# A change to a kernel

A Trainium2 kernel in raw Bass. Each change is traced through the code before it is run; then its result is given, and at the end why.

## The inputs

From the reference program:

~~~python
D_MODEL = 1024
BATCH = 1
SEQ = 512
DEPTH = 2
DEC_BATCH = 8
DEC_SEQ = 1
PAST_LEN = 2048
PAGE_SIZE = 128
D_SSM = D_MODEL // 2
SSM_GROUP = 16
N_GROUPS = D_SSM // SSM_GROUP
SSM_N = 64
N_HEADS = 8
HEAD_DIM = 64
D_ATT = N_HEADS * HEAD_DIM
IDX_HEADS = 8
IDX_DIM = 64
INDEX_TOPK = 256
Q_BLOCK = 32
IDX_SCALE = IDX_DIM ** -0.5 * IDX_HEADS ** -0.5
ATT_SCALE = HEAD_DIM ** -0.5
D_FF = 2816
EPS = 1e-6
IN_WIDTHS = (D_SSM, D_ATT, D_ATT, D_ATT, IDX_HEADS * IDX_DIM, IDX_DIM, IDX_HEADS, D_MODEL, D_MODEL)
IN_WIDTH = sum(IN_WIDTHS)
kernel_name = "hybrid_s5_dsa_macaron_decode_step"
_gather_rows = jax.vmap(lambda rows, ids: rows[ids])
~~~

The reference program's inputs, by name, type and shape:

~~~text
x_prompt: float32 [1, 512, 1024]
x_sample: float32 [8, 1, 1024]
cache_k: float32 [2, 160, 128, 8, 64]
cache_v: float32 [2, 160, 128, 8, 64]
cache_idx_k: float32 [2, 160, 128, 64]
state_ssm_re: float32 [2, 8, 32, 64]
state_ssm_im: float32 [2, 8, 32, 64]
page_table: int32 [8, 16]
c_prompt: float32 [1, 1024]
c_sample: float32 [8, 1024]
mod_w: float32 [2, 1024, 9216]
mod_b: float32 [2, 9216]
norm_pre: float32 [2, 3, 1024]
norm_post: float32 [2, 3, 1024]
ffn1_in: float32 [2, 1024, 5632]
ffn1_out: float32 [2, 2816, 1024]
w_in: float32 [2, 1024, 4680]
ssm_log_dt: float32 [2, 32]
ssm_a_re: float32 [2, 32, 64]
ssm_a_im: float32 [2, 32, 64]
ssm_b_re: float32 [2, 32, 64, 16]
ssm_b_im: float32 [2, 32, 64, 16]
ssm_c_re: float32 [2, 32, 16, 64]
ssm_c_im: float32 [2, 32, 16, 64]
ssm_d: float32 [2, 512]
glu_w: float32 [2, 512, 1024]
glu_v: float32 [2, 512, 1024]
w_branch_attn: float32 [2, 512, 1024]
w_out: float32 [2, 1024, 1024]
ffn2_in: float32 [2, 1024, 5632]
ffn2_out: float32 [2, 2816, 1024]
~~~

## The kernel

This version passes the check below. Parts that the changes do not touch are left out, as marked.

~~~python
import concourse.bass as bass
import concourse.mybir as mybir
import numpy as np
FP32 = mybir.dt.float32
FP32R = mybir.dt.float32r
BF16 = mybir.dt.bfloat16
I32 = mybir.dt.int32
ALU = mybir.AluOpType
ACT = mybir.ActivationFunctionType
AX = mybir.AxisListType
P = 128
EPS = 1e-6
BIG = 1e30
CAUSAL_FILL = -3.0e38
TAKEN = -3.3e38
class Chain:
    def __init__(self, eng, sem):
        self.eng, self.sem, self.n, self.off = eng, sem, 0, None
    def __call__(self, ins):
        ins.then_inc(self.sem, 1)
        self.n += 1
        return ins
    def wait(self, back=0):
        self.eng.wait_ge(self.sem, self.n - back if self.off is None else self.off + (self.n - back))
    def step(self, ins):
        self(ins)
        self.wait()
    def rolled(self, trips, per, body, first=0):
        n0 = self.n
        if trips - first > 1:
            with self.eng.Fori(first, trips - 1) as i:
                self.off = (i - first) * per if first else i * per
                body(i)
                assert self.n == n0 + per, (self.n - n0, per)
            self.off = None
            self.n = n0 + (trips - 1 - first) * per
        n1 = self.n
        body(trips - 1)
        assert self.n == n1 + per, (self.n - n1, per)
class Chunk:
    def __init__(self, base, shift, elems, before, in_place=False):
        self.before = before
        self.slot, self.shift, self.elems, self.base, self.in_place = base % 4, shift, elems, base, in_place
    def number(self, plus=0):
        return self.base + plus if self.shift is None else self.shift + (self.base + plus)
    def arrivals(self):
        n = 16 * (self.base // 4 + 1) + self.before
        return n if self.shift is None else self.shift * 4 + n
def build(nc, io, dims):
    (L, T, DEC, DM, DFF, DSSM, GC, NG, NS, H, HD, IH, IDX, PAST, PAGE, NPHYS, TOPK_P, TOPK_S) = dims
    KD = DM // P
    TOK = T + DEC
    HALF = TOK // 2
    TT = T // P
    NC = 1 + DEC
    FT = DFF // P
    FH = [(FT // 4 + 1) * 2, FT - (FT // 4 + 1) * 2]
    NPG = PAST // PAGE
    GP = NG // 2
    DA = H * HD
    HPAD = TOK
    W_U, W_Q, W_V, W_QI = 0, DSSM, DSSM + 2 * DA, DSSM + 3 * DA
    W_KI = W_QI + IH * IDX
    KIW = IDX + IH
    W_GA = W_KI + KIW
# ... lines 66 to 72 stand in the diff
        def __init__(self, phase, trips, first_tile, group=None, of_layer=0, mods_before=0, opening='stage', rate=1):
            self.phase, self.trips, self.first_tile, self.opening = phase, trips, first_tile, opening
            self.group, self.of_layer, self.mods_before, self.rate = group, of_layer, mods_before, rate
    def gate_phases(l):
# ... lines 77 to 84 stand in the diff
            ffn1 = ([Gates('f1i0', 1, 0), Gates('f1j0', n0 - 1, 2, ahead, l, mods, 'after plain')],
                    [Gates('f1i1', left, 0, ahead + n0 - 1, l, mods + n0 - 1),
                     Gates('f1j1', n1 - left, 2 * left, opening='after mods')])
        if l < L - 1:
            mods = FIRST_BESIDE + l * GROUPS
            ffn2 = ([Gates('f2i0', 1, 0), Gates('f2j0', n0 - 1, 2, 0, l + 1, mods, 'after plain')],
                    [Gates('f2i1', n1, 0, n0 - 1, l + 1, mods + n0 - 1)])
        else:
            ffn2 = ([Gates('f2i0', n0, 0)], [Gates('f2i1', n1, 0)])
        return {1: ffn1, 2: ffn2}
    def mods_added(l):
        return 1 + FIRST_BESIDE + l * GROUPS
    OUT_PAIRS = (1, 0, 2, 3)
    def in_phases(segments):
        return [(s.phase, 4 * s.trips, BLK, 2 * s.trips, 2 * s.trips) for s in segments]
    plans = []
    c = a = d = 0
    for l in range(L):
        phases, evicts_a, evicts_d = {}, {}, {}
        segments = gate_phases(l)
        for name, chunks, elems, ea, ed in (
                [('mod', 0, BLK, MOD_PAIRS, MOD_PAIRS)] * (l == 0) +
                in_phases(segments[1][0]) + [('f1o0', 16, FH[0] // 2 * P, 8, 0)] +
                in_phases(segments[1][1]) + [('f1o1', 16, FH[1] // 2 * P, 0, 8),
                ('qi', 4, BLK, 4, 0), ('ki', 1, KD * KIW, 1, 0), ('u', 4, BLK, 4, 0), ('gates', 16, BLK, 16, 0),
                ('qk', 8, BLK, 8, 0), ('v', 4, BLK, 5, 0),
                ('glu', 16, 4 * P, 0, 0), ('br', 8, 4 * P, 0, 8), ('wo', 8, BLK, 8, 0)] +
                in_phases(segments[2][0]) + [('f2o0', 16, FH[0] // 2 * P, 8, 0)] +
                in_phases(segments[2][1]) + [('f2o1', 16, FH[1] // 2 * P, 0, 8)]):
            phases[name] = (c, chunks, elems)
            evicts_a[name], evicts_d[name] = a, d
            c, a, d = c + chunks, a + ea, d + ed
        plans.append((phases, evicts_a, evicts_d, segments))
    CHUNKS = c
    q_hold = nc.dram_tensor("q_hold", (DEC, DA), FP32, kind="Internal").ap()
    x_hold = nc.dram_tensor("x_hold", (P, KD * TOK), FP32, kind="Internal").ap()
    sizes = [e for plan in plans for (_, n, e) in plan[0].values() for _ in range(n)]
    def in_place(base):
        return any(plan[0]['qi'][0] <= base < plan[0]['f2i0'][0] for plan in plans)
    def sb(name, shape, dt=FP32):
        return nc.alloc_sbuf_tensor(name, shape, dt)
    x_at = (nc.sbuf_base + 31) // 32 * 32
    if x_at > nc.sbuf_base:
        nc.alloc_sbuf_tensor("align", [P, x_at - nc.sbuf_base], mybir.dt.uint8)
    xT = sb("xT", [P, KD, TOK])
    h_at = (nc.sbuf_base + 31) // 32 * 32
    h_hi = nc.alloc_sbuf_tensor("h_hi", [P, KD, HPAD], FP32R)
    l_at = (nc.sbuf_base + 31) // 32 * 32
    h_lo = nc.alloc_sbuf_tensor("h_lo", [P, KD, HPAD], FP32R)
    modT = sb("modT", [P, 72, NC])
    vecT = sb("vecT", [P, 124])
    preA = sb("preA", [P, 3, KD, NC])
    postG = sb("postG", [P, 3, KD, NC])
    c_st = sb("c_st", [P, 4, P], FP32R)
    c32 = sb("c32", [P, KD, 32])
    ident = sb("ident", [P, P])
    ones = sb("ones", [P, P])
    halves_sel = sb("halves_sel", [P, 2 * NC])
    samesample = sb("samesample", [P, P])
    before = sb("before", [P, P])
    steps = sb("steps", [P, P])
    pT_at = (nc.sbuf_base + 31) // 32 * 32
    pT = sb("pT", [P, 2, T])
    spread = sb("spread", [DEC, P])
    owner = sb("owner", [P, DEC])
    lastpage = sb("lastpage", [P, 1])
    parity = sb("parity", [P, 2])
    ident32 = sb("ident32", [P, 2 * GC])
    r_s = sb("r_s", [P, DEC])
    R_s = sb("R_s", [P, DEC])
    small = sb("small", [P, DEC])
    std = sb("std", [P, TT + 1])
    r_tok = sb("r_tok", [P, TT + 1])
    R_tok = sb("R_tok", [P, TT + 1])
    t_tok = sb("t_tok", [P, TT + 1])
    ssq = sb("ssq", [P, TT + 1])
    hs = sb("hs", [P, 3, KD, DEC])
    eps = sb("eps", [P, 1])
    pages = sb("pages", [P, 2], I32)
    pagef = sb("pagef", [P, 2])
# ... lines 165 to 553 left out
    def split_here(phase, i):
        return not (phase in ('f1i0', 'f2i0') and type(i) is int and i == 0)
# ... lines 556 to 566 left out
    def layer(l):
# ... lines 568 to 575 left out
        def chunk(name, j, i=0, stride=0):
            base = phases[name][0] + j
            if type(i) is int:
# ... lines 579 to 581 left out
        def rows_of(name, k0, nk, col, width, lds=lds):
            return W[name][lds, k0 * P if type(k0) is int else 0:(k0 + nk) * P if type(k0) is int else nk * P,
# ... lines 584 to 588 left out
        class parts:
            def sync(sp):
# ... lines 591 to 605 left out
                def mod_load(s, i, m, j):
                    sp.wait_ge(mod_used, i * (4 * s.rate) + (OPENED + 4 * (s.mods_before + m) + j - 3))
                    sp.dma_start(mod_stage[j][:].rearrange("p (k n) -> p k n", k=2),
                                 rows_of('mod_w', 2 * j, 2, i * (512 * s.rate) + (s.group + m) * 512, 512, bass.ds(s.of_layer, 1)))\
                        .then_inc(mod_full[j], 16)
                def ffn_in(s, name, f0):
                    phase = s.phase
                    def pair(i):
                        for j in range(4):
                            load(chunk(phase, j, i, 4),
                                 rows_of(name, 0, KD, (j % 2) * DFF + (f0 + s.first_tile + i * 2 + j // 2) * P, P))
                            if s.group is not None:
                                if type(i) is int and i == j == 0 and phase in ('f1j0', 'f2j0'):
                                    sp.wait_ge(h_lo_ready, (N + (1 if phase == 'f1j0' else 3)) * KD)
                                if s.rate == 1:
# ... lines 621 to 624 left out
                        if type(i) is int and i == 0 and phase == 'f2j0':
# ... lines 626 to 744 left out
            def scalar(act):
# ... lines 746 to 789 left out
                if l == 0:
                    for g in range(MOD_PAIRS):
                        mod_pair(g)
                    split(chunk('f1i0', 0))
                    split(chunk('f1i0', 1))
# ... lines 795 to 809 left out
                def ffn_in(s):
                    phase = s.phase
                    ea, ed = evicts_a[phase], evicts_d[phase]
                    def body(i):
                        for m in range(2):
# ... lines 815 to 824 left out
                            if s.group is not None and (m == 1 or s.rate == 2):
                                n = m if s.rate == 2 else 0
                                act.wait_ge(mod_used, i * (4 * s.rate) + (OPENED + 4 * (s.mods_before + n) + 4))
                                act.wait_ge(rows_turned, i * s.rate + (MOD_PAIRS + s.mods_before + n))
                                nc.scalar.activation(modrow[:], PS[:, 3, 0, 0:256], ACT.Copy).then_inc(rows_copied, 1)
                        if type(i) is int and i == 0 and phase == 'f2j0':
# ... lines 831 to 858 left out
                if l == 0:
                    split(chunk('f1i0', 2))
                    y_std(0)
                else:
                    y_std(N)
                    split(chunk('f1i0', 2))
# ... lines 865 to 1131 left out
            def tensor(pe):
# ... lines 1133 to 1137 left out
                def mod_rows(s, i, m, j):
                    pe.wait_ge(mod_full[j], i * (16 * s.rate) + 16 * (OPENED // OPEN + s.mods_before + m + 1))
# ... lines 1140 to 1241 left out
                def ffn_in(s, j=None):
# ... lines 1243 to 1245 left out
                    if s.opening != 'after plain':
                        pe.wait_ge(ev_d, ed)
                    def turn_beside(i, m=0):
                        pe.wait_ge(mod_added, i * s.rate + (s.mods_before + m))
                        if i is s.trips:
                            kept_running(PS[:, 3, 1, :], 3)
                        pe.wait_ge(rows_copied, i * s.rate + (s.mods_before + m))
# ... lines 1253 to 1255 left out
                    def body(i, h_waits=None):
                        if h_waits is not None:
                            tiles_together((0, 1, 2), [chunk(phase, q, i, 4) for q in range(3)], (h_hi, h_lo), h_waits)
                        for m in range(2):
                            for gu in range(2):
# ... lines 1261 to 1265 left out
                                elif m == gu == 0 and beside:
                                    if not (type(i) is int and i == 0):
                                        pe.wait_ge(ev_d, i * 2 + ed)
                                    pair = 0
                                else:
# ... lines 1271 to 1273 left out
                                    if pair == 3 and type(i) is int and s.opening == 'after mods':
# ... lines 1275 to 1277 left out
                                if m == gu == 0 and type(i) is int:
                                    evicted(phase)
                                if gu == 0 and beside and (m and s.rate == 2 or not m and not (type(i) is int and i == 0)):
                                    turn_beside(i, m)
                                if gu == 1 and beside and (m or s.rate == 2):
                                    for j in range(4):
                                        mod_rows(s, i, m if s.rate == 2 else 0, j)
                    if j is not None:
                        pe.wait_ge(hs_ready, j + 1)
                    def trip(i):
                        body(i, KD * j if j is not None and type(i) is int else None)
                        if type(i) is int and phase == 'f2j0':
# ... lines 1290 to 1294 left out
                def ffn_out(phase, n, adds, mods):
# ... lines 1296 to 1299 left out
                    with pe.Fori(0, 2) as i:
                        for u in range(4):
                            if u:
                                evicted(phase)
                            if u == 2 and mods is not None:
                                pe.wait_ge(mod_added, mods + 1)
# ... lines 1306 to 1308 left out
                def ffn(which, j):
                    for half in range(2):
                        for s in segments[which][half]:
                            ffn_in(s, j if s.phase in ('f1i0', 'f2i0') else None)
# ... lines 1313 to 1320 left out
                else:
                    evicted('f1i0')
# ... lines 1323 to 1709 left out
            def vector(dve):
# ... lines 1711 to 1736 left out
                if l == 0:
                    for g in range(MOD_PAIRS):
                        pair_added(g)
                    split(chunk('f1i0', 0))
                    split(chunk('f1i0', 1))
                    dve.wait_ge(ev_d, MOD_PAIRS)
                    dve.sem_inc(mod_added, 1)
                    scales(0, post=False)
                def clear_sum():
                    own.step(nc.vector.memset(ssum[:], 0.0))
                def add_square(n):
                    dve.wait_ge(sq_ready, n + 1)
                    if n:
                        dve.wait_ge(sq_added, n)
                    nc.vector.tensor_tensor(ssum[:], ssum[:], sq[:, n % 2, :], ALU.add).then_inc(sq_added, 1)
                def clear_gated_sums(acc):
                    own.step(nc.vector.memset(acc[:], 0.0))
                def gated_sums(j, m, acc):
                    n = j * KD + m
                    dst, x, y = tmpn[:, m % 2], xT[:, m], yT[:, m]
                    own(nc.vector.scalar_tensor_tensor(dst[:, 0:T], y[:, 0:T], postG[:, j % 3, m, 0:1], x[:, 0:T], ALU.mult, ALU.mult))
                    own.step(nc.vector.tensor_tensor(small[:], y[:, T:TOK], postG[:, j % 3, m, 1:NC], ALU.mult))
                    own(nc.vector.tensor_tensor(dst[:, T:TOK], small[:], x[:, T:TOK], ALU.mult))
                    own(nc.vector.tensor_tensor(hf[:, m % 2, T:TOK], small[:], small[:], ALU.mult))
                    if m < KD - 1:
                        add_square(n + KD)
                    own.wait()
                    if n:
                        dve.wait_ge(xg_added, n)
                    nc.vector.tensor_tensor(acc[:, 0], acc[:, 0], dst, ALU.add).then_inc(xg_added, 1)
                    if n:
                        dve.wait_ge(gsq_added, n)
                    dve.wait_ge(gsq_ready, n + 1)
                    nc.vector.tensor_tensor(acc[:, 1], acc[:, 1], hf[:, m % 2], ALU.add).then_inc(gsq_added, 1)
                r_wide, R_wide = PS[:, 3, 0, :], PS[:, 3, 1, :]
                def y_roots(n):
                    dve.wait_ge(std_ready, 2 * n)
                    nc.vector.reciprocal(r_tok[:], std[:]).then_inc(root_ready, 1)
                def x_roots(j):
                    dve.wait_ge(root_ready, 2 * j + 2)
                    dve.wait_ge(sums_ready, j + 2)
                    xg, gg = PS[:, 0, 1, 0:TT + 1], PS[:, 1, 0, 0:TT + 1]
                    own.step(nc.vector.tensor_tensor(t_tok[:], r_tok[:], gg, ALU.mult))
                    own.step(nc.vector.scalar_tensor_tensor(t_tok[:], xg, 2.0, t_tok[:], ALU.mult, ALU.add))
                    own.step(nc.vector.tensor_tensor(t_tok[:], t_tok[:], r_tok[:], ALU.mult))
                    nc.vector.scalar_tensor_tensor(ssq[:], t_tok[:], 1.0 / DM, ssq[:], ALU.mult, ALU.add).then_inc(ssq_ready, 1)
                    dve.wait_ge(std_ready, 2 * j + 3)
                    nc.vector.reciprocal(R_tok[:], std[:]).then_inc(root_ready, 1)
                def stepped(j, k):
                    own.step(nc.vector.scalar_tensor_tensor(tmpn[:, k % 2, 0:T], yT[:, k, 0:T], postG[:, j % 3, k, 0:1],
                                                            r_wide, ALU.mult, ALU.mult))
                    nc.vector.tensor_tensor(xT[:, k, 0:T], xT[:, k, 0:T], tmpn[:, k % 2, 0:T], ALU.add).then_inc(x_ready, 1)
                def normed(j, k):
                    n = j * KD + k
                    if j:
                        dve.wait_ge(x_ready, n - KD + 1)
                    if n >= 2:
                        dve.wait_ge(h_hi_ready, n - 1)
                    nc.vector.tensor_tensor(sq[:, n % 2, 0:T], xT[:, k, 0:T], R_wide, ALU.mult).then_inc(xn_ready, 1)
                def first_modulate():
                    dve.wait_ge(std_ready, 1)
                    nc.vector.reciprocal(R_tok[:], std[:]).then_inc(root_ready, 1)
                    own(nc.vector.tensor_copy(ssq[:], PS[:, 0, 0, 0:TT + 1]))
                    dve.wait_ge(r_spread, 1)
                    for k in range(KD):
                        normed(0, k)
                def step_and_modulate(j):
                    x_roots(j - 1)
                    dve.wait_ge(r_spread, 2 * j)
                    for k in range(KD):
                        stepped(j - 1, k)
                        if k == 0:
                            dve.wait_ge(r_spread, 2 * j + 1)
                        normed(j, k)
                def ffn_in(s):
                    phase, first_group = s.phase, s.group
                    ea, ed, hh = evicts_a[phase], evicts_d[phase], hid_done(s)
                    def rows_beside(i, m=0):
                        dve.wait_ge(rows_turned, i * s.rate + (MOD_PAIRS + s.mods_before + m))
                        if phase == 'f2j0':
                            dve.wait_ge(vec_ready, l + 2)
                        bias = vecT[:, bass.ds(i * (4 * s.rate) + (48 + 4 * (first_group + m) - 4), 4)]
                        nc.vector.tensor_tensor(modT[:, bass.ds(i * (4 * s.rate) + (4 * (first_group + m) - 4), 4), :],
                                                PS[:, 3, 1, 0:4 * NC].rearrange("p (q c) -> p q c", c=NC),
                                                bias.unsqueeze(2).to_broadcast([P, 4, NC]), ALU.add).then_inc(mod_added, 1)
                    def body(i):
                        for m in range(2):
# ... lines 1824 to 1830 stand in the diff
                            up = 0 if m == 1 and first_group is not None else 2 * m + 1
                            nc.vector.tensor_tensor(hidf[:, m, :].rearrange("p (a n) -> p a n", a=2),
                                                    sil[:, m, :].rearrange("p (a n) -> p a n", a=2),
                                                    PS[:, up, :, 0:HALF], ALU.mult).then_inc(ev_d, 1)
                            dve.wait_ge(ev_d, i * 2 + (ed + m + 1))
                            dve.wait_ge(hid_hi_ready, i * 2 + (hh + m + 1))
# ... lines 1837 to 1844 stand in the diff
                def ffn_out(phase):
                    def body(i):
                        for u in range(4):
                            split(chunk(phase, 2 * u + 2, i, 8))
                            split(chunk(phase, 2 * u + 3, i, 8))
                    trips(dve, 2, body)
                def ffn_out_added(phase, norm, gate=None):
                    clear_sum()
                    if gate is not None:
                        clear_gated_sums(acc_ffn)
                    for m in range(KD):
                        split(chunk(phase, 2 * m + 2))
                        split(chunk(phase, 2 * m + 3))
                        ym = yT[:, m, :].rearrange("p (b n) -> p b n", b=2)
                        dve.wait_ge(chunk_used, chunk(phase, 2 * m + 1).number(1))
                        nc.vector.tensor_tensor(ym, ym, PS[:, OUT_PAIRS[m % 4], :, 0:HALF], ALU.add).then_inc(ev_d, 1)
                        if gate is not None:
                            dve.wait_ge(ev_d, evicts_d[phase] + m + 1)
                            gated_sums(gate, m, acc_ffn)
                        elif m < KD - 1:
                            add_square(8 * norm + m)
                def ffn(which, norm, gate=None):
                    for s in segments[which][0]:
                        ffn_in(s)
                    ffn_out(f'f{which}o0')
                    dve.wait_ge(ev_a, evicts_a[f'f{which}o0'] + 8)
                    for s in segments[which][1]:
                        ffn_in(s)
                    if which == 1:
                        dve.wait_ge(mod_added, mods_added(l))
                        if l == 0:
                            scales(0, pre=False)
                        scales(1)
                        scales(2)
                    elif not is_last:
                        dve.wait_ge(mod_added, mods_added(l) + FT // 2 - 1)
                        scales(0)
                    ffn_out_added(f'f{which}o1', norm, gate)
                if l == 0:
                    split(chunk('f1i0', 2))
                    first_modulate()
                else:
                    y_roots(N)
                    split(chunk('f1i0', 2))
                    step_and_modulate(N)
                ffn(1, N + 1, N)
                y_roots(N + 1)
                split(chunk('qi', 2))
                step_and_modulate(N + 1)
                split(chunk('qi', 3))
                own.step(nc.vector.scalar_tensor_tensor(page_no[:], layer_no[:], float(NPHYS), pagef[:, 0:1], ALU.mult, ALU.add))
                nc.vector.tensor_copy(idxp[:], page_no[:]).then_inc(page_rows_ready, 1)
                def V(i):
                    return sm[:, i, :]
                def tt(o, a, b, op):
                    own.step(nc.vector.tensor_tensor(o, a, b, op))
                def ts(o, a, s1, s2, o1, o2=None):
                    own.step(nc.vector.tensor_scalar(o, a, s1, s2, o1, o2) if o2 is not None else
                             nc.vector.tensor_scalar(o, a, s1, None, o1))
                def stt(o, a, s, b, o1, o2):
                    own.step(nc.vector.scalar_tensor_tensor(o, a, s, b, o1, o2))
                eye8 = ident[0:DEC, 0:DEC].unsqueeze(2).to_broadcast([DEC, DEC, IH])
                IDX_SCALE = IDX ** -0.5 * IH ** -0.5
                def samples_operands():
                    own.step(nc.vector.memset(qs[:], 0.0))
                    for r in range(2):
                        for s in range(2):
                            own(nc.vector.tensor_copy(
                                qs[64 * s:64 * s + 64, s].rearrange("p b (f r) -> p r f b", r=2)[:, r],
                                qiT[64 * r:64 * r + 64, :, T:TOK]))
                    dve.wait_ge(w_turned, 1)
                    own(nc.vector.tensor_copy(w_s[:, 0:IDX], PS[0:DEC, 2, 0, 0:IDX]))
                    own.step(nc.vector.tensor_scalar(w_s[:, IDX:KIW], PS[0:DEC, 2, 0, IDX:KIW], IDX_SCALE, None, ALU.mult))
                    own(nc.vector.tensor_tensor(wdg[:], w_s[:, IDX:KIW].unsqueeze(1).to_broadcast([DEC, DEC, IH]), eye8, ALU.mult))
                    own(nc.vector.tensor_copy(knb[:].rearrange("p (b g) -> p b g", g=NPG),
                                              kiT[0:IDX, T:TOK].unsqueeze(2).to_broadcast([IDX, DEC, NPG])))
                    own.wait()
                    dve.sem_inc(smp_ready, 1)
                def new_keys():
                    dve.wait_ge(first_scored, 1)
# ... lines 1925 to 2690 left out
~~~

## The check

Each version is built for the chip and then run in the instruction-level simulator with its race detector on. The run must end, and the outputs must be finite and agree with the reference within bounds. A version can fail by a data race, a semaphore race, a deadlock, NaN or inf, wrong values, a read of memory that it has not written, or a refusal by the build. The simulator fills memory that was never written with NaN and refuses most reads of bytes that still belong to an earlier tile. The race detector takes semaphore waits and drains, with what follows from them, as order. Queue order serves between TensorE's matmuls and transposes, except in the row-tile case below; on another engine it does not order a compute instruction's write after an earlier compute instruction's read, whatever the distance. It also counts as data races, when nothing orders them, two engines on one PSUM bank and 32-partition quadrant, reads included; two matmuls from different row tiles of one tiling mode into one bank and quadrant; and two Pool instructions in which different Q7 cores both read or both write the same 16 partitions, the cores being counted from each operand's start partition. A wait on an engine's compute instruction covers its earlier compute instructions. Most reads of SBUF or PSUM bytes last written under another tensor's name are refused, padding included.

## Change 1, to the kernel above

~~~diff
--- before.py
+++ after.py
@@ -66,7 +66,7 @@
     LC = 4
     BLK = 8 * P
     GROUPS = 9 * DM // 512
-    MOD_FIRST = 8
+    MOD_FIRST = 4
     MOD_PAIRS = MOD_FIRST // 2
     FIRST_BESIDE = GROUPS - MOD_FIRST
     class Gates:
@@ -77,8 +77,11 @@
         n0, n1 = FH[0] // 2, FH[1] // 2
         ahead = n0 - 1 + n1
         if l == 0:
-            ffn1 = ([Gates('f1i0', 1, 0), Gates('f1j0', n0 - 1, 2, MOD_FIRST, 0, 0, 'after plain')],
-                    [Gates('f1i1', n1, 0, MOD_FIRST + n0 - 1, 0, n0 - 1)])
+            early = 2 * (n0 - 1)
+            left = FIRST_BESIDE - early
+            ffn1 = ([Gates('f1i0', 1, 0), Gates('f1j0', n0 - 1, 2, MOD_FIRST, 0, 0, 'after plain', rate=2)],
+                    [Gates('f1i1', left, 0, MOD_FIRST + early, 0, early),
+                     Gates('f1j1', n1 - left, 2 * left, opening='after mods')])
         else:
             left = GROUPS - ahead - (n0 - 1)
             mods = FIRST_BESIDE + (l - 1) * GROUPS + ahead
@@ -1824,7 +1827,7 @@
                             if m or split_here(phase, i):
                                 split(chunk(phase, 2 * m + 2, i, 4))
                             split(chunk(phase, 2 * m + 3, i, 4))
-                            if m == 1 and first_group is not None and not (type(i) is int and i == 0):
+                            if m == 1 and first_group is not None and s.rate == 1 and not (type(i) is int and i == 0):
                                 rows_beside(i)
                             dve.wait_ge(ev_a, i * 2 + (ea + m + 1))
                             dve.wait_ge(chunk_used, chunk(phase, 2 * m + 1, i, 4).number(1))
@@ -1837,8 +1840,8 @@
                             f = bass.ds(i * 2 + (s.first_tile + m), 1)
                             nc.vector.tensor_tensor(hid_lo[:, f, :], hidf[:, m:m + 1, :], hid_hi[:, f, :].bitcast(FP32),
                                                     ALU.subtract).then_inc(hid_lo_ready, 1)
-                            if m == 1 and first_group is not None and s.rate == 2:
-                                rows_beside(i, 1)
+                            if first_group is not None and s.rate == 2 and (m or not (type(i) is int and i == 0)):
+                                rows_beside(i, m)
                     each(dve, s.trips, body)
                     if first_group is not None:
                         rows_beside(s.trips)
~~~

### Trace

1. The hunks.
- Hunk 1: `MOD_FIRST` 8→4, so `MOD_PAIRS` 4→2 and `FIRST_BESIDE` 10→14. It touches the opening's counts, the chunk plan, `mod_added`, `rows_turned`, `mod_used`, `mod_full`.
- Hunk 2: in layer 0, `f1j0` gets `rate=2`, `f1i1` shrinks to `left` trips, and a plain `f1j1` follows.
- Hunk 3: the call `rows_beside(i)` at the start of m=1 is restricted to rate 1.
- Hunk 4: at rate 2 the vector engine calls `rows_beside(i, m)` at the end of each m, skipping (0,0). It reads `PS[:, 3, 1]` and writes `modT`.

2. Group coverage. GROUPS = 9·1024/512 = 18. FT = 22, FH = [12, 10], n0 = 6, n1 = 5. The opening covers groups 0–3. `early` = 10, so `f1j0` with 5 trips of two covers 4–13. `left` = 14−10 = 4, so `f1i1` covers 14–17 in 4 trips. `f1j1` has 1 trip with first tile 8, so tiles 0–7 and 8–9 make up FH[1] = 10. No group or tile is missed or repeated.

3. Later layers. `mods_added(0)` = 1+14 = 15: one opening increment, 10 from `f1j0`, 4 from `f1i1`. `f2j0` starts at mods 14 with 5 groups, `f2i1` at 19 with 5, then layer 1's `f1j0` at 14+10 = 24 with 5 and `f1i1` at 29 with 3. 5+5+5+3 = 18, total 1+32 = `mods_added(1)`. The wait `mods_added(l) + FT // 2 - 1` = 25 equals 1+14+10. The counts agree.

4. Chunk plan. `f1i1` has 16 chunks and `f1j1` 4, together the former 20; evictions are 8+2 in place of 10. The chunk cursor and eviction counters at `f1o1` do not shift apart from the opening's. `f1i0` already runs with one trip, so a single trip through `each` is legal.

5. Indices in `rows_beside`. The base is `i*8 + 4*(4+m) - 4`. At (0,1) that is 16, group 4. At (1,0) it is 20, group 5. At (2,1) it is 32, group 8. The final `rows_beside(5)` gives 52, group 13. Bias columns are 48 higher, up to 103 of 124. The DRAM column `i*1024 + (4+m)*512` at (4,1) starts at 6656, inside 9216. Writer, loader and bias name the same group each time.

6. Semaphore values at rate 2. Let k = 2i+m−1 be the row set turned at (i,m). PE waits `mod_added` ≥ 2i+m = k+1, which is the opening plus k earlier adds. It waits `rows_copied` ≥ k+1, and the scalar engine makes one copy per m. The vector engine waits `rows_turned` ≥ 2+k+1. First: turn (0,1) needs mod_added 1 and rows_copied 1. Middle: turn (2,0), k=3, needs 4 and 4. Last: turn (5,0), k=9, needs 10 and 10, with the vector wait at 12. Each bank-3 read thus follows its own turn and precedes the next one.

7. Does PE overwrite rows in `PS[:, 3, 0]` before the copy? `mod_rows(i,0)` at m=0, gu=1 follows turn (i,0), which waits for the copy of (i−1,1). `mod_rows(i,1)` follows turn (i,1), which waits for the copy of (i,0). `modrow` is rewritten only after `rows_turned` ≥ 2i+2+n, the turn of the preceding set. For (0,0) there is no turn in this phase; the opening's own waits are left out.

8. Could the queues form a cycle? Suppose the vector engine still added (i,0) after `split(chunk(phase, 4...))` and `split(5)` at m=1. A next-trip weight load may sit behind `mod_load(i+1,0,j)`, which waits for `mod_rows(i,1)`, which follows turn (i,1), which waits for the add of (i,0). That would be a cycle. Hunk 4 puts this add at the end of m=0, before those splits, and hunk 3 removes the late call, so no duplicate add remains.

9. The other arc: the add (i,1) at the end of m=1 comes after splits 4 and 5. Those loads need at most `mod_rows(i,1)` done. PE reaches it with turn (i,1) fed by the add at the end of m=0 and the scalar copy (i,0) at the end of m=0. Up pair 0 needs the m=0 gate evicted, which the scalar engine does in m=0. Nothing there needs the add (i,1). Turn (i+1,0) needs it, and that belongs to the next trip. The exact interleaving of loads at rate 2 is left out; either plausible arrangement by j leaves these arcs acyclic.

10. At the end of m=0 in trip i ≥ 1, the vector engine waits for turn (i,0), issued in m=0, gu=0. That turn needs the add (i−1,1) and the copy (i−1,1), both from trip i−1. The wait is met.

11. Neighbours on the vector engine. `rows_beside` now sits between the m=0 `hid_lo` subtract and the m=1 splits. It touches `modT` and bank 3 only. The rewrite of `hidf[:, 0]` next trip is preceded by `dve.wait_ge(ev_d, i*2 + (ed + m + 1))` of m=1, a wait on a later vector instruction that covers the earlier read. Moving the add removes no wait.

12. PSUM banks. `PS[:, 3, 0]` and `PS[:, 3, 1]` are separate 2 KiB banks, while m=1's up product uses pair 0. The Trainium skill's PSUM page makes same-bank, same-quadrant access by two engines an error; here the turn's wait on `mod_added` and the add's wait on `rows_turned` alternate PE and vector on bank (3,1).

13. What does `f1o0` wait for before using pair 3? `pe.wait_ge(mod_added, mods + 1)` needs mods = 10 after the change if it is to count every add itself. The argument's computation is left out. If it ignored rate, only the last add would be left uncounted by PE's waits on `mod_added`. The printed counters all multiply by `s.rate`, so no fault can be drawn.

14. `f1j1` in layer 0 takes pair 3 again at m=1, gu=1, and `opening='after mods'` selects a guarded branch, whose lines are left out. It is the same opening layer 1 uses after its own `f1i1`. Pair 0 is covered by `pe.wait_ge(ev_d, ed)`, since the opening is not 'after plain'.

15. Are four opening groups enough for `scales(0, post=False)`? They fill `modT[0:16]`, two vectors of 1024. The pre half is all that is formed there; the post half runs after `mod_added` reaches 15. If the first two vectors are shift and scale, every read is written first; the body of `scales` is left out. The concurrent `modT` writes begin at column 16, clear of those columns.

16. `OPENED` and `OPEN` are left out. `mod_full` needs `OPENED // OPEN` exact; halving the opening's pairs keeps that for 4 or 8 stage slots if OPENED scales from 32 to 16 loads.

17. Forecast: a pass. The riskiest new access is the add of (i,0) from bank (3,1) at the end of m=0; it is closed by `dve.wait_ge(rows_turned, ...)` before it and `pe.wait_ge(mod_added, ...)` before the next turn. The remaining risk lies in unseen lines, chiefly the opening's counts and the wait value of `f1o0`.

Verdict before the run: it passes the check (chance of passing: 75 in 100).

### Result

The version passed the check. It also gave the right result on a Trainium2 chip.

## Why change 1 passed

A near version deadlocked:

~~~text
DeadlockException: Deadlock detected!
simulate(): machine quiescent with 9 timeline(s) still parked — deadlock:
  Core 0: ACT waits for SP, SP waits for PE, PE waits for DVE, DVE waits for ACT.
  The program has branches, so an instruction said to be still to come may never run.
  Core 0: ACT is stuck at I-2293 (RegisterAlu, just before kernel.py:759): stage_full1 (Sem101) is 80 and must be >= 96. SP I-477 (DMACopy, kernel.py:602) adds 16 on each pass of its loop, and SP is stuck in that loop at I-29773; 52 more instructions would add to it.
[cut]
~~~

From that version to this one:

~~~diff
--- before.py
+++ after.py
@@ -1828,5 +1828,5 @@
                                 split(chunk(phase, 2 * m + 2, i, 4))
                             split(chunk(phase, 2 * m + 3, i, 4))
-                            if m == 1 and first_group is not None and not (type(i) is int and i == 0):
+                            if m == 1 and first_group is not None and s.rate == 1 and not (type(i) is int and i == 0):
                                 rows_beside(i)
                             dve.wait_ge(ev_a, i * 2 + (ea + m + 1))
@@ -1841,6 +1841,6 @@
                             nc.vector.tensor_tensor(hid_lo[:, f, :], hidf[:, m:m + 1, :], hid_hi[:, f, :].bitcast(FP32),
                                                     ALU.subtract).then_inc(hid_lo_ready, 1)
-                            if m == 1 and first_group is not None and s.rate == 2:
-                                rows_beside(i, 1)
+                            if first_group is not None and s.rate == 2 and (m or not (type(i) is int and i == 0)):
+                                rows_beside(i, m)
                     each(dve, s.trips, body)
                     if first_group is not None:
~~~

The place most easily broken is the add of row set (i,0) at rate 2. PE cannot start turn (i,1) until that add is counted: `pe.wait_ge(mod_added, i * s.rate + (s.mods_before + m))`. `mod_rows(i,1)` follows that turn, and next-trip row loads wait for it: for (i+1,0,j), `mod_used` must reach 8i+OPENED+5+j, while `mod_rows(i,0)` leaves it at 8i+OPENED+4.

The near version called `rows_beside(i)` at m=1, after the splits of chunks 4 and 5, which are next-trip weights. The message's ring fits: ACT wants a weight arrival (`stage_full1` 80, needs 96), SP waits for PE (likely `mod_used`), PE for DVE (likely `mod_added`), DVE for ACT (the wait is not printed; likely inside a split). Which trip stalled cannot be told, since `before` and the rate-2 load order are left out.

The passing version bars that call with `s.rate == 1` and issues `rows_beside(i, m)` at the end of m=0, ahead of those splits. The set (i,1) is added after them, which is safe so long as no load that those splits wait for is queued behind one that needs turn (i+1,0), the first to need that add. The rate-2 load order is left out; the pass shows that it keeps to this. The deciding rule, from the code and the message: an engine must not wait for a load before doing the work that the load's issuer awaits.

The trace in hindsight. The forecast was right. Two steps say too much. Step 9 calls either arrangement of the row loads acyclic. An order that put `mod_load(i+1,1,0)` ahead of chunk 1 of trip i+1 would be a cycle: that load needs `mod_used` at 8i+OPENED+9, so `mod_rows(i+1,0)`, so turn (i+1,0), so the add (i,1), which stands after the split of that chunk. Step 11 says that `rows_beside` touches `modT` and bank 3 only; it also reads its bias from `vecT`, as it did before the change.

Step 8 decided it: it built the cycle for an add left behind the splits and named both edits that remove it; the near version's run showed that ring, with ACT between DVE and SP where the step put the split's load directly. Step 10 closes its arc; step 9 closes the other only for a load order that keeps the m=1 row loads behind the weights of those splits.

Recounted: groups 4+10+4 = 18, `mods_added(0)` = 15, final turn (5,0) at `mod_added` 10 and `rows_turned` 12.

Step 9 partly, and 13 to 16, rested on left-out lines (load order, `f1o0`'s `mods`, the 'after mods' branch, `scales`, `OPENED`); the pass settles those doubts for the simulator, and the correct chip run agrees.

To carry over. When a beside-the-loop task is done twice per trip instead of once, check that each consumer step stands before any wait for a load queued behind the buffer which that step helps to free.
